# A change to a kernel

A Trainium2 kernel in Tile. Each change is traced through the code before it is run; then its result is given, and at the end why.

## The inputs

From the reference program:

~~~python
D_MODEL = 1024
BATCH = 1
SEQ = 2048
DEPTH = 1
DEC_BATCH = 8
DEC_SEQ = 8
PAST_LEN = 16384
PAGE_SIZE = 128
D_PLE = 256
CONF_WIDTH = D_MODEL // 2
CONF_K = 31
DN_HEADS = 4
DN_HEAD_DIM = 128
DN_WIDTH = DN_HEADS * DN_HEAD_DIM
DN_CONV_K = 4
MIX_WIDTH = CONF_WIDTH + DN_WIDTH
IN_COLS = 2 * CONF_WIDTH + 4 * DN_WIDTH + 2 * DN_HEADS
D_FF = 2816
FFN_CONV_K = 3
CHUNK = 64
EPS = 1e-6
kernel_name = 'hybrid_conformer_gdn_step'
_drawn_inputs = setup_inputs
def setup_inputs(seed: int = 0) -> dict:
    key = jax.random.key(seed)
    ks = jax.random.split(key, 32)
    nrm = lambda k, shape, s=1.0: jax.random.normal(k, shape, jnp.float32) * s
    gain = lambda k, shape: 1.0 + 0.02 * jax.random.normal(k, shape, jnp.float32)
    dt = jnp.exp(jax.random.uniform(ks[20], (DEPTH, DN_HEADS), jnp.float32, np.log(1e-3), np.log(1e-1)))
    return {
        'x_prompt': nrm(ks[0], (BATCH, SEQ, D_MODEL)),
        'x_sample': nrm(ks[1], (DEC_BATCH, DEC_SEQ, D_MODEL)),
        'p_prompt': nrm(ks[2], (DEPTH, BATCH, SEQ, D_PLE)),
        'p_sample': nrm(ks[3], (DEPTH, DEC_BATCH, DEC_SEQ, D_PLE)),
        'state_conf_buf': nrm(ks[4], (DEPTH, DEC_BATCH, CONF_K - 1, CONF_WIDTH), 0.5),
        'state_dn_conv_buf': nrm(ks[5], (DEPTH, DEC_BATCH, DN_CONV_K - 1, 3 * DN_WIDTH)),
        'state_dn_S': nrm(ks[6], (DEPTH, DEC_BATCH, DN_HEADS, DN_HEAD_DIM, DN_HEAD_DIM)),
        'state_ffn_buf': nrm(ks[7], (DEPTH, DEC_BATCH, FFN_CONV_K - 1, 2 * D_FF)),
        'norm_mix_g': gain(ks[8], (DEPTH, D_MODEL)),
        'w_in': nrm(ks[9], (DEPTH, D_MODEL, IN_COLS), D_MODEL ** -0.5),
        'conf_dw_w': nrm(ks[10], (DEPTH, CONF_K, CONF_WIDTH), CONF_K ** -0.5),
        'conf_dw_b': nrm(ks[11], (DEPTH, CONF_WIDTH), 0.01),
        'conf_ln_g': gain(ks[12], (DEPTH, CONF_WIDTH)),
        'conf_ln_b': nrm(ks[13], (DEPTH, CONF_WIDTH), 0.02),
        'dn_conv_w': nrm(ks[14], (DEPTH, DN_CONV_K, 3 * DN_WIDTH), DN_CONV_K ** -0.5),
        'dn_a_log': jnp.log(jax.random.uniform(ks[15], (DEPTH, DN_HEADS), jnp.float32, 1.0, 16.0)),
        'dn_dt_bias': dt + jnp.log(-jnp.expm1(-dt)),
        'dn_norm_g': gain(ks[16], (DEPTH, DN_HEAD_DIM)),
        'w_out': nrm(ks[17], (DEPTH, MIX_WIDTH, D_MODEL), MIX_WIDTH ** -0.5),
        'norm_ffn_g': gain(ks[18], (DEPTH, D_MODEL)),
        'w_up': nrm(ks[19], (DEPTH, D_MODEL, 2 * D_FF), D_MODEL ** -0.5),
        'ffn_conv_w': nrm(ks[21], (DEPTH, FFN_CONV_K, 2 * D_FF), FFN_CONV_K ** -0.5),
        'ffn_conv_b': nrm(ks[22], (DEPTH, 2 * D_FF), 0.01),
        'w_down': nrm(ks[23], (DEPTH, D_FF, D_MODEL), D_FF ** -0.5),
        'w_ple': nrm(ks[24], (DEPTH, D_PLE, D_MODEL), D_PLE ** -0.5),
        'w_ple_gate': nrm(ks[25], (DEPTH, D_MODEL, D_MODEL), D_MODEL ** -0.5),
        'norm_final_g': gain(ks[26], (D_MODEL,)),
    }
def setup_inputs(seed=0):
    import zlib
    import numpy as np
    out = dict(_drawn_inputs(seed))
    spreads = {}
    factors = {'conf_dw_b': 7.29,
     'conf_ln_g': 6.374,
     'conf_ln_b': 7.336,
     'dn_norm_g': 7.175,
     'norm_ffn_g': 2.908,
     'ffn_conv_b': 8.0,
     'norm_final_g': 2.788}
    for name, (base, spread) in spreads.items():
        noise = np.random.default_rng([zlib.crc32(name.encode()), seed]).standard_normal(out[name].shape)
        drawn = base * np.exp(spread * noise) if base else spread * noise
        out[name] = __import__('jax').numpy.asarray(drawn.astype(out[name].dtype))
    for name, factor in factors.items():
        out[name] = (out[name] * factor).astype(out[name].dtype)
    return out
~~~

## The kernel

This version passes the check below. Parts that the changes do not touch are left out, as marked.

~~~python
from contextlib import ExitStack
import concourse.bass as bass
import concourse.tile as tile
from concourse import mybir
from concourse.masks import make_identity
from concourse._compat import with_exitstack
F32 = mybir.dt.float32
F32R = mybir.dt.float32r
I32 = mybir.dt.int32
AF = mybir.ActivationFunctionType
ALU = mybir.AluOpType
PSUM = bass.MemoryType.PSUM
DRAM = bass.MemoryType.DRAM
P = 128
D = 1024
KD = D // P
SEQ = 2048
NSQ = 8
LSQ = 8
NSAM = NSQ * LSQ
H = 4
CW = 512
FT = 22
# ... lines 24 to 26 left out
NTS = (2, 3, 3, 3, 3, 2)
NPASS = len(NTS)
NTM = max(NTS)
NMAX = max(n * P + (NSAM if i == NPASS - 1 else 0) for i, n in enumerate(NTS))
RSQ = 20
# ... lines 32 to 39 stand in the diff
    ctx: ExitStack,
    tc: tile.TileContext,
    x_prompt, x_sample, p_prompt, p_sample, st_conf, st_dn, st_S, st_ffn,
    norm_mix_g, w_in, conf_dw_w, conf_dw_b, conf_ln_g, conf_ln_b, dn_conv_w, dn_a_log, dn_dt_bias,
    dn_norm_g, w_out, norm_ffn_g, w_up, ffn_conv_w, ffn_conv_b, w_down, w_ple, w_ple_gate, norm_final_g,
    y_prompt, y_sample, o_conf_p, o_dn_p, o_S_p, o_ffn_p, o_conf_s, o_dn_s, o_S_s, o_ffn_s,
):
    nc = tc.nc
    V, A, G, T, SY = nc.vector, nc.scalar, nc.gpsimd, nc.tensor, nc.sync
    cpool = ctx.enter_context(tc.tile_pool(name="cpool", bufs=1))
    big = ctx.enter_context(tc.tile_pool(name="big", bufs=1))
    wp = ctx.enter_context(tc.tile_pool(name="wp", bufs=2))
    rp = ctx.enter_context(tc.tile_pool(name="rp", bufs=2))
    dp = ctx.enter_context(tc.tile_pool(name="dp", bufs=2))
    pg = ctx.enter_context(tc.tile_pool(name="pg", bufs=3, space=PSUM))
    pm = ctx.enter_context(tc.tile_pool(name="pm", bufs=2, space=PSUM))
    pd = ctx.enter_context(tc.tile_pool(name="pd", bufs=3, space=PSUM))
    dr = ctx.enter_context(tc.tile_pool(name="dr", bufs=2, space=DRAM))
    hw = ctx.enter_context(tc.tile_pool(name="hw", bufs=1, space=DRAM))
    uid = [0]
    def nm(s):
        uid[0] += 1
        return f"{s}_{uid[0]}"
    def const(shape, dt=F32, name="c"):
        return cpool.tile(shape, dt, tag=name, name=name)
    def bank():
        return pm.tile([P, 512], F32, tag="m", name=nm("m"))
    def dbank():
        return pd.tile([P, 512], F32, tag="d", name=nm("d"))
    def gbank():
        return pg.tile([P, 512], F32, tag="g", name=nm("g"))
    def bc(ap, n, axis):
        s = list(ap.shape)
        s.insert(axis, n)
        return ap.unsqueeze(axis).to_broadcast(s)
    def mm(out, lhsT, rhs, start, stop, skip=True):
        T.matmul(out, lhsT=lhsT, rhs=rhs, start=start, stop=stop, skip_group_check=skip)
    def trn(out, in_):
# ... lines 78 to 84 stand in the diff
        else:
            e.tensor_scalar(out=out, in0=in0, scalar1=s1, scalar2=s2, op0=op0, op1=op1)
    def tt(e, out, a, b, op):
        e.tensor_tensor(out=out, in0=a, in1=b, op=op)
    def act(out, in_, f=AF.Copy, **kw):
        A.activation(out, in_, f, **kw)
    MUL, ADD, SUB, MAX = ALU.mult, ALU.add, ALU.subtract, ALU.max
    ident = const([P, P], name="ident")
# ... lines 93 to 110 left out
    one1 = const([P, P], name="one1")
    V.memset(one1, 1.0)
    def xio(name, shape=(P, D)):
        return wp.tile(list(shape), F32, tag="xio", name=nm(name), bufs=3)
    def raw_tile(name, shape=(P, KD, P)):
        return wp.tile(list(shape), F32, tag="xio", name=nm(name), bufs=3)
    def t_tile(name="t"):
        return rp.tile([P, NMAX], F32, tag="t", name=nm(name), bufs=3)
    def r_tile(tag, w=NMAX, dt=F32):
        return rp.tile([P, w], dt, tag=tag, name=nm(tag), bufs=3)
    def srow_tile():
        return rp.tile([P, NSQ, 38], F32, tag="srow", name=nm("srow"), bufs=2)
    def h_tile(name="h"):
        return rp.tile([P, 512], F32, tag="h", name=nm(name), bufs=2)
    def pair(tag, bufs, dt=F32):
        return dp.tile([P, 2, P], dt, tag=tag, name=nm(tag), bufs=bufs)
    def load_T(name, rows, ncol, dst=None):
        R = sum(r.shape[0] for r in rows)
        nb = ncol // P
# ... lines 130 to 132 left out
        for c0 in range(0, ncol, D):
# ... lines 134 to 148 left out
    W = {}
# ... lines 150 to 167 left out
    cfh = const([P, 4, 30 + NSAM], name="cfh")
# ... lines 169 to 174 left out
    def staged(items, stages, stagger=1):
        st = [dict() for _ in items]
        out = []
        for tick in range((len(items) - 1) * stagger + len(stages)):
            for i, it in enumerate(items):
                k = tick - i * stagger
                if 0 <= k < len(stages):
                    out.append((tick, lambda f=stages[k], a=st[i], it=it: f(a, *it)))
        return out
    def run(thunks):
        for _, f in thunks:
            f()
    def split(src, hi, lo, hi_e="a", lo_e="g"):
        if hi_e == "a":
            act(hi, src)
# ... lines 190 to 196 stand in the diff
        w = w_tile()
        if key in halves:
            SY.dma_start(w.bitcast(F32), halves[key])
        else:
# ... lines 201 to 210 stand in the diff
        return ready.pop(0)
    def cols(w, c):
        return w.rearrange("(k p) c -> p k c", p=P)[:, :, c:c + P]
    def load_w(name, *at):
        key = (name, *at)
        if name == "ba":
            return ba_weights()
        if name == "down":
            nk = min(FG, FT - at[0])
            w = KD // nk * P
            rows = w_down[0, at[0] * P:(at[0] + nk) * P, :].rearrange("(k p) c -> p k c", p=P)
            return wblock(key, rows[:, :, at[1] * w:(at[1] + 1) * w], nk=nk)
        w = dict(w_in=w_in, w_out=w_out, w_up=w_up, w_gate=w_ple_gate)[name][0]
        return wblock(key, cols(w, at[0]), lo_e="v" if name in ("w_in", "w_out") and at[0] // P % 2 else "g")
    def gemm(ps, w, m, nk):
        whi, wlo = w
        mhi, mlo = m
        for k in range(nk):
# ... lines 229 to 237 stand in the diff
            k *= d
        t = dp.tile([P, RSQ if tag == "r" else 4], F32, tag=tag + "t", name=nm("rt"), bufs=2)[:p, :k]
        xh = dp.tile([P, RSQ if tag == "r" else 4], F32, tag=tag + "x", name=nm("rx"), bufs=2)[:p, :k]
        if len(x.shape) == 3:
            t, xh = (a.rearrange("p (i j) -> p i j", j=x.shape[2]) for a in (t, xh))
        ts(V, t.bitcast(I32), x.bitcast(I32), 1, ALU.arith_shift_right)
        ts(V, y.bitcast(I32), t.bitcast(I32), -1.0, MUL, float(0x5F3759DF), ADD)
        ts(V, xh, x, -0.5, MUL)
        for _ in range(3):
# ... lines 247 to 256 left out
    def token_rs(acc, q):
        ps = bank()
        for i, (t, c0, L) in enumerate(q.tiles):
            mm(ps[:L, t:t + 1], acc[:, c0:c0 + L], one1[:, 0:1], i == 0, i == len(q.tiles) - 1)
        v = dp.tile([P, 8], F32, tag="var", name=nm("var"), bufs=2)
        rs = dp.tile([P, 8], F32, tag="rsv", name=nm("rsv"), bufs=2)
# ... lines 263 to 274 left out
        for off, q0, ln in seg(q):
# ... lines 276 to 286 left out
    def make_pass(ip):
        q = Pass()
        q.ip = ip
        q.t0 = sum(NTS[:ip]) * P
        q.nt = NTS[ip]
        q.np = q.nt * P
        q.sam = ip == NPASS - 1
        q.n = q.np + (NSAM if q.sam else 0)
        q.tiles = [(t, t * P, P) for t in range(q.nt)] + ([(q.nt, q.np, NSAM)] if q.sam else [])
        return q
    def load_x(q, c0, L):
        xt = xio("xt")
        SY.dma_start(xt[:L], x_prompt[0, q.t0 + c0:q.t0 + c0 + L, :] if L == P else
# ... lines 300 to 308 stand in the diff
            for half in range(2):
                act(dbank()[:L], s["xt"][:L, half * 512:half * 512 + 512], AF.Square, accum_out=sx[:L, half:half + 1])
            v, rs = (dp.tile([P, 1], F32, tag="sy", name=nm("sy"), bufs=2) for _ in range(2))
            tt(V, v[:L], sx[:L, 0:1], sx[:L, 1:2], ADD)
            ts(V, v[:L], v[:L], 1.0 / D, MUL, EPS, ADD)
            rsqrt(rs[:L], v[:L])
            s["dg"] = dg = dp.tile([P, P], F32, tag="dg", name=nm("dg"), bufs=2)
            ts(V, dg[:L, :L], ident[:L, :L], rs[:L, 0:1], MUL)
        def turn(s, t, c0, L):
            xt = s["xt"]
            for half in range(2):
# ... lines 320 to 322 left out
                act(xt[:, half * 4 * L:(half + 1) * 4 * L], ps[:, :4 * L])
            SY.dma_start(q.xT[:, :, c0:c0 + L], xt[:, 0:KD * L].rearrange("p (b l) -> p b l", l=L))
        def bcast(s, t, c0, L):
            dg = s["dg"]
            ps = dbank()
            mm(ps[:, 0:L], one1[:L, :], dg[:L, :L], True, True)
            s["rb"] = dg[:, 0:L]
# ... lines 330 to 369 stand in the diff
                z.QKs = smb[:, 0:256].rearrange("p (h i) -> p h i", h=H)
                z.Ts = smb[:, 256:512].rearrange("p (h i) -> p h i", h=H)
            z.ssk, z.ssq, z.rk, z.irk = sm("ssk"), sm("ssq"), sm("rk"), sm("irk")
            G.memset(z.ssk, 1.0)
# ... lines 374 to 380 stand in the diff
            G.tensor_copy(row[:, 0:3], dnh[:, j, 0:3])
            if sam:
                G.tensor_copy(srow[:, :, 0:3], dnS[:, j, 4:28].rearrange("p (s r) -> p s r", r=3))
            ps = gbank()
            gemm_w(ps[:, :n], w, q.hT, 0, n)
            to_row(q, row, srow, 3, ps, lambda o, i, *a: act(o, i))
# ... lines 387 to 398 left out
        def dn_tail(j):
            if j < 8:
                y = z.qk[:, 4 + j if j < 4 else j - 4, :]
                ss = z.ssq if j < 4 else z.ssk
                ps = bank()
                sq = t_tile("sq")
                act(sq[:, :n], y[:, :n], AF.Square)
                for t, c0, L in tiles:
                    mm(ps[:L, t:t + 1], sq[:, c0:c0 + L], one1[:, 0:1], t == 0, t == len(tiles) - 1)
                V.tensor_copy(ss[:, 0:nt, j % 4], ps[:, 0:nt])
                if sam:
                    V.tensor_copy(ss[:NSAM, nt:nt + 1, j % 4], ps[:NSAM, nt:nt + 1])
            else:
                h, y = j - 8, z.y
                ps = bank()
                for t in range(nt):
                    trn(ps[:, t * P:(t + 1) * P], y[:, t * P:(t + 1) * P])
                tt(V, z.vtk[:, 0:nt, h * P:(h + 1) * P], ps[:, :nt * P].rearrange("p (t c) -> p t c", c=P),
                   bc(z.irk[:, 0:nt, h], P, 2), MUL)
                if sam:
                    ps = bank()
# ... lines 420 to 426 stand in the diff
            act(th[:, :n], ps[:, :n], AF.Tanh, scale=0.5)
# ... lines 428 to 437 stand in the diff
                for g in range(2):
                    SY.dma_start(st[:120, g], st_conf[0, 4 * g:4 * g + 4, :, b * P:(b + 1) * P].rearrange(
# ... lines 440 to 450 stand in the diff
            act(th[:, :n], pt[:, :n], AF.Tanh, scale=0.5)
            def put(o, i, off, ln):
                a = th[:, off:off + ln]
                stt(V, o, sv(a) if len(o.shape) == 3 else a, 1.0, i, ADD, MUL)
            to_row(q, row, srow, 30, z.pv, put)
            G.tensor_copy(cfh[:, b, 0:30], row[:, np_:np_ + 30])
            if sam:
                G.tensor_copy(sv(cfh[:, b, 30:30 + NSAM]), srow[:, :, 30:38])
        def conf_sam(b, t0):
            cfS, row, srow = W["cf"], z.rows[:, b, :], sr[b]
            ys = sv(row[:, 30 + np_:30 + n])
            win = raw_tile("win", (P, 4, NSQ, 31))
            for t in range(4):
                tt(V, win[:, t], srow[:, :, t0 + t:t0 + t + 31], bc(cfS[:, b, 0:31], NSQ, 1), MUL)
            V.tensor_reduce(out=ys[:, :, t0:t0 + 4].rearrange("p s t -> p t s"), in_=win,
                            axis=mybir.AxisListType.X, op=ADD)
            if t0:
                ts(V, row[:, 30 + np_:30 + n], row[:, 30 + np_:30 + n], cfS[:, b, 31:32], ADD)
        accs = {}
        def conv(b, t0, t1):
            cfS, row = W["cf"], z.rows[:, b, :]
            if t0 == 0:
                accs[b] = rp.tile([P, NMAX], F32, tag="cacc", name=nm("cacc"), bufs=1)[:, 0:np_]
            acc, o = accs[b], row[:, 30:30 + np_]
            for tap in range(t0, t1):
                w = cfS[:, b, tap:tap + 1]
                i, d = row[:, tap:tap + np_], o if tap == 30 else acc
# ... lines 478 to 491 stand in the diff
            G.memset(bt, 0.0)
            for t, c0, L in tiles:
                trn(ps[:L, t * 16:(t + 1) * 16], basb[:, c0:c0 + L])
# ... lines 495 to 502 stand in the diff
            xx = sm("xx")
            tt(V, xx, ba[:, :, 4:8], bc(W["dtb"], NG, 1), ADD)
            yy = sm("yy")
            ts(V, yy, xx, -1.0, MUL)
            tt(V, yy, yy, xx, MAX)
            act(yy, yy, AF.Exp, scale=-1.0)
            z.xx, z.yy = xx, yy
        def soft():
            xx, yy = z.xx, z.yy
            s1 = sm("s1")
            ts(V, s1, yy, 2.0, ADD)
            V.reciprocal(s1, s1)
# ... lines 515 to 530 stand in the diff
            grhs = flat(gg[:, 0:nt, :])
# ... lines 532 to 538 stand in the diff
                tt(V, gsel, bc(seqm, H, 2), bc(gg[:NSAM, nt, :], NSQ, 1), MUL)
                ps = bank()
                gs = gg[:NSAM, nt, :]
                mm(ps[:NSAM, 0:4], Us, gs, True, False)
                mm(ps[:NSAM, 4:8], Ls, gs, False, True)
                z.egs = dp.tile([NSAM, 2, H], F32, tag="egs", name=nm("egs"), bufs=1)
# ... lines 545 to 550 left out
        def k_norm(h0):
            def u(a):
                return a[:, :, h0:h0 + 2]
            ssk, rk, be, nb, irk, eg = z.ssk, z.rk, z.be, z.nb, z.irk, z.eg
            ts(V, u(ssk), u(ssk), EPS, ADD)
            rsqrt(u(rk), u(ssk))
            tt(V, u(be), u(be), u(rk), MUL)
            stt(V, u(nb), u(be), -1.0, u(rk), MUL, MUL)
            ts(V, u(be)[:, 0:nt], u(be)[:, 0:nt], -1.0, MUL)
            tt(V, u(irk), u(ssk), u(rk), MUL)
            tt(V, u(eg[:, 1]), u(eg[:, 1]), u(rk)[:, 0:nt], MUL)
            if sam:
                tt(V, z.egs[:, 1, h0:h0 + 2], z.egs[:, 1, h0:h0 + 2], rk[:NSAM, nt, h0:h0 + 2], MUL)
# ... lines 564 to 583 left out
        def gram_q(s, t, c0, L, h0, um, lm, nm_o, qk_o):
# ... lines 585 to 590 left out
        def q_decay(s, t, c0, L, h0, um, lm, nm_o, qk_o):
            pv = dbank()[:, 0:2 * P].rearrange("p (h i) -> p h i", h=2)
# ... lines 593 to 596 left out
            tt(V, qd, qd, de[:, :, :L], MUL)
        units = [[(t, c0, L, h0, Um, Lm, lambda t=t: NM(t), lambda t=t: QK(t)) for t, c0, L in tiles[:nt]]
                 for h0 in (0, 2)]
        def inv_begin():
            scr = dr.tile([4, NH, B, B], F32, tag="scr", name=nm("scr"))
            for b in range(4):
# ... lines 603 to 609 stand in the diff
            for hf in range(2):
                SY.dma_start(z.Ab[hf * 64:hf * 64 + 4 * NH], scr.rearrange("b q j i -> (b q) j i"))
            z.Tb = Tb = zf[:, B * B:B * B + B * 16].rearrange("p (i c) -> p i c", c=16)
            G.memset(Tb, 0.0)
            for hf in range(2):
                G.affine_select(out=Tb[hf * 64:(hf + 1) * 64], in_=Tb[hf * 64:(hf + 1) * 64],
                                compare_op=ALU.not_equal, fill=1.0, base=-16 * hf, pattern=[[1, B], [-1, 16]],
                                channel_multiplier=0)
        def inv_step(j):
            w = min(j + 1, 16)
            m = B - 1 - j
            tv = t_tile("tv")[:, 0:m * w].rearrange("p (i c) -> p i c", c=w)
            tt(V, tv, bc(z.Ab[:, j, j + 1:B], w, 2), bc(z.Tb[:, j, 0:w], m, 1), MUL)
            tt(V, z.Tb[:, j + 1:B, 0:w], z.Tb[:, j + 1:B, 0:w], tv, ADD)
        def inv_end():
# ... lines 625 to 629 left out
        def q_norm():
# ... lines 631 to 674 left out
        def inv_b(s, t, c0, hp, full=False):
# ... lines 676 to 726 left out
        sums, last = {}, {}
# ... lines 728 to 831 left out
        def ln_a(s, tl):
# ... lines 833 to 835 left out
            for i, (t, c0, _) in enumerate(tl):
# ... lines 837 to 839 left out
                st = dp.tile([P, 6], F32, tag="st", name=nm("st"), bufs=2)
# ... lines 841 to 849 left out
        def ln_b(s, tl):
# ... lines 851 to 855 left out
        def swish(b):
            cfS, y = W["cf"], q.cc[:, b, 0:n]
            th = t_tile()
            act(th[:, :n], y, AF.Tanh, scale=cfS[:, b, 32:33], bias=cfS[:, b, 33:34])
            act(y, y, AF.Identity, scale=cfS[:, b, 32:33], bias=cfS[:, b, 33:34])
            stt(V, y, th[:, :n], 1.0, y, ADD, MUL)
# ... lines 862 to 927 stand in the diff
                q.mx = big.tile([P, 2, KD, NMAX], F32R, tag="H1", name=nm("mx"))
            src = q.cc[:, b, 0:q.n] if b < 4 else q.zs[:, b - 4, 0:q.n]
            split(src, q.mx[:, 0, b, 0:q.n], q.mx[:, 1, b, 0:q.n], "a", "g" if b % 3 == 0 else "v")
        return [((), lambda b=b: part(b)) for b in range(KD)]
    def units_w(q):
        n = q.n
        def proj(ob):
            if ob == 0:
                q.X = big.tile([P, KD, NMAX], F32, tag="X", name=nm("X"), bufs=2)
                SY.dma_start(q.X[:, :, 0:n], q.xT)
# ... lines 938 to 944 stand in the diff
        return [((("w_out", ob * P),), lambda ob=ob: proj(ob)) for ob in range(KD)]
    def units_norm(q):
        n = q.n
# ... lines 948 to 964 stand in the diff
        z = {}
        def begin():
            z["f"] = big.tile([P, 2 * FG * 2 * NMAX], F32R, tag="F", name=nm("fbuf"))
            if sam:
                z["st"] = big.tile([P, 2 * FT, 2 * NSQ], F32, tag="zs", name=nm("fst"))
                load_T("fst", [st_ffn[0].rearrange("s r c -> (s r) c")], 2 * DFF, z["st"])
        def half(col):
            ffS = W["ff"]
            w = get()
            y = r_tile("y")
            row = r_tile("row", NMAX + 3)
            srow = srow_tile() if sam else None
            G.tensor_copy(row[:, 0:2], ffh[:, col, 0:2])
# ... lines 978 to 984 stand in the diff
            if sam:
                G.tensor_copy(ffh[:, col, 2:18].rearrange("p (s r) -> p s r", r=2), srow[:, :, 8:10])
            for tap in (1, 0):
                for o, i in taps(q, y, row, srow, tap):
                    stt(V, o, i, ffS[:, col, tap:tap + 1], o, MUL, ADD)
# ... lines 990 to 996 left out
        def val(f, slot, j):
            y = half(FT + f)
            tt(V, y[:, :n], y[:, :n], z["g"][:, :n], MUL)
            split(y[:, :n], ff_ap(slot, 0, j, 0, n), ff_ap(slot, 1, j, 0, n))
        def down(nk, slot, i):
# ... lines 1002 to 1008 stand in the diff
                tt(V, xs, xs, ps[:, :n], ADD)
        out.append(((), begin))
        pend = []
        for g0 in range(0, FT, FG):
            slot = (g0 // FG) % 2
            nk = min(FG, FT - g0)
# ... lines 1015 to 1021 left out
    def units_x2(q):
        def part(b):
            if b == 0:
                q.x2 = big.tile([P, 2, KD, NMAX], F32R, tag="H2", name=nm("x2"))
            split(q.X[:, b, 0:q.n], q.x2[:, 0, b, 0:q.n], q.x2[:, 1, b, 0:q.n], "a", "v" if b % 2 else "g")
        def pT():
            q.pT = big.tile([P, 2, 2, NMAX], F32R, tag="zs", name=nm("pT"))
# ... lines 1029 to 1038 left out
    def units_l(q):
        n = q.n
        def ple(ob):
            if ob == 0:
                q.acc2 = rp.tile([P, NMAX], F32, tag="acc", name=nm("acc"), bufs=1)
            praw = r_tile("row", NMAX + 3)[:, 0:2 * P].rearrange("p (k c) -> p k c", c=P)
            SY.dma_start(praw, cols(w_ple[0], ob * P))
            ph, pl = (r_tile("y", NMAX, F32R)[:, 0:2 * P].rearrange("p (k c) -> p k c", c=P) for _ in range(2))
            split(praw, ph, pl)
            w = get()
            pp = bank()
# ... lines 1050 to 1056 stand in the diff
            xs = q.X[:, ob, 0:n]
            stt(V, xs, th[:, :n], 0.5, xs, MUL, ADD)
            add_sq(q.acc2[:, :n], xs, ob == 0)
            ts(V, xs, xs, gains[:, ob, 2:3], MUL)
# ... lines 1061 to 1073 left out
    def store_T(src, R, nb, outs):
        for b0 in range(0, nb, 8):
            k = min(8, nb - b0)
            st = xio("so")
# ... lines 1078 to 1088 left out
        st = xio("so", (P, CW))
        ps = bank()
# ... lines 1091 to 1099 left out
    def ba_weights():
        w = w_tile()
        bah = w[:, 0]
# ... lines 1103 to 1110 left out
        halves["ba"] = hw.tile([P, KD, P], F32, tag="halves_ba", name="halves_ba")
        SY.dma_start(halves["ba"], bah.bitcast(F32))
        return bah, None
    def merge(front, back):
        out, k = [], 0
        for i, u in enumerate(front):
            out.append(u)
            while k < len(back) and back[k][0] * len(front) <= i + 1:
                out.append(back[k][1:])
                k += 1
        return out + [u[1:] for u in back[k:]]
    ps_ = [make_pass(ip) for ip in range(NPASS)]
    def small():
        load_small()
        for name, src in (("dtb", dn_dt_bias), ("nea", dn_a_log)):
            W[name] = load_bcast(name, src)
        act(W["nea"], W["nea"], AF.Exp)
# ... lines 1128 to 1136 stand in the diff
        w = units_w(q)
# ... lines 1138 to 1152 stand in the diff
            plan += merge(units_f(q), back)
    for keys, _ in plan:
        stream.extend(keys)
    for _, f in plan:
# ... lines 1157 to 1163 left out
def kernel(**inputs):
# ... lines 1165 to 1171 left out
    for name in _INS:
        a = _np.ascontiguousarray(inputs[name])
        arrays[f"in_{name}_dram"] = a
        args.append(nc.dram_tensor(f"in_{name}_dram", a.shape, _mybir.dt.from_np(a.dtype), kind="ExternalInput").ap())
    for i, shape in enumerate(_OUTS):
        args.append(nc.dram_tensor(f"out_{i}_dram", shape, _mybir.dt.float32, kind="ExternalOutput").ap())
# ... lines 1178 to 1181 left out
~~~

## The check

Each version is built for the chip and then run in the instruction-level simulator with its race detector on. The run must end, and the outputs must be finite and agree with the reference within bounds. A version can fail by a data race, a semaphore race, a deadlock, NaN or inf, wrong values, a read of memory that it has not written, or a refusal by the build. The simulator fills memory that was never written with NaN and refuses most reads of bytes that still belong to an earlier tile. Tile gives a tile its slot at its first write; tiles of one tag take their slots in the order in which the code first writes them, while other ready work may be reordered; a deadlock over slots is found when the kernel is built. The race detector takes semaphore waits and drains, with what follows from them, as order. Queue order serves between TensorE's matmuls and transposes, except in the row-tile case below; on another engine it does not order a compute instruction's write after an earlier compute instruction's read, whatever the distance. It also counts as data races, when nothing orders them, two engines on one PSUM bank and 32-partition quadrant, reads included; two matmuls from different row tiles of one tiling mode into one bank and quadrant; and two Pool instructions in which different Q7 cores both read or both write the same 16 partitions, the cores being counted from each operand's start partition. A wait on an engine's compute instruction covers its earlier compute instructions. Most reads of SBUF or PSUM bytes last written under another tensor's name are refused, padding included.

## Change 1, to the kernel above

~~~diff
--- before.py
+++ after.py
@@ -32,8 +32,7 @@
 OFF = 9
 ZB = 3
 STAG = (1, 1)
-SAM0 = 0
-SAMD = 1
+LIVE = ("ssk", "ssq", "rk", "irk", "be", "gg", "nb", "xx", "yy")
 B = 32
 @with_exitstack
 def step_kernel(
@@ -78,7 +77,7 @@
         k = in_.shape[0]
         T.transpose(out, in_, ident[:k, :k])
     def stt(e, out, in0, scalar, in1, op0, op1):
-        e.scalar_tensor_tensor(out=out, in0=in0, scalar=scalar, in1=in1, op0=op0, op1=op1)
+        return e.scalar_tensor_tensor(out=out, in0=in0, scalar=scalar, in1=in1, op0=op0, op1=op1)
     def ts(e, out, in0, s1, op0, s2=None, op1=None):
         if op1 is None:
             e.tensor_scalar(out=out, in0=in0, scalar1=s1, scalar2=None, op0=op0)
@@ -190,7 +189,7 @@
         else:
             V.tensor_copy(hi, src)
         tt(G if lo_e == "g" else V, lo, src, hi.bitcast(F32), SUB)
-    halves = {}
+    halves, seen = {}, set()
     def w_tile():
         return wp.tile([P, 2, KD, P], F32R, tag="w", name=nm("w"), bufs=3)
     def wblock(key, src, hi_e="a", lo_e="g", nk=KD):
@@ -201,10 +200,14 @@
             raw = raw_tile("raw")
             SY.dma_start(raw if nk == KD else raw.rearrange("p (k o) c -> p k (o c)", k=nk), src)
             split(raw, w[:, 0], w[:, 1], hi_e, lo_e)
+            if key[0] in ("w_up", "down") and key not in seen and (key[1] // P + key[-1]) % 2:
+                seen.add(key)
+                return w[:, 0], w[:, 1]
             halves[key] = hw.tile([P, 2, KD, P], F32, tag=nm("halves"), name=nm("halves"))
             SY.dma_start(halves[key], w.bitcast(F32))
         return w[:, 0], w[:, 1]
-    stream, ready = [], []
+    stream, ready, hold = [], [], {}
+    alone = {("w_in", c + b * P) for c in (0, CW) for b in (3, 0)}
     def get():
         while len(ready) < 3 and stream:
             ready.append(load_w(*stream.pop(0)))
@@ -229,9 +232,11 @@
             mm(ps, whi(k), mhi(k), k == 0, False, skip=False)
             mm(ps, whi(k), mlo(k), False, False, skip=False)
             mm(ps, wlo(k), mhi(k), False, k == nk - 1, skip=False)
+    def halfs(a):
+        return a[:, 0], a[:, 1]
     def gemm_w(ps, w, hT, c0, cw):
         gemm(ps, (lambda k: w[0][:, k, :], lambda k: w[1][:, k, :]),
-             (lambda k: hT[:, 0, k, c0:c0 + cw], lambda k: hT[:, 1, k, c0:c0 + cw]), KD)
+             (lambda k: hT[0][:, k, c0:c0 + cw], lambda k: hT[1][:, k, c0:c0 + cw]), KD)
     def rsqrt(y, x, tag="r"):
         p, k = x.shape[0], 1
         for d in x.shape[1:]:
@@ -300,9 +305,9 @@
                      x_sample.rearrange("s t d -> (s t) d"))
         return xt
     def units_a(q):
-        q.xT = dr.tile([P, KD, q.n], F32, tag="xT", name=nm("xT"), bufs=2)
-        st = [dict() for _ in q.tiles]
         def fetch(s, t, c0, L):
+            if t == 0:
+                q.xT = dr.tile([P, KD, q.n], F32, tag="xT", name=nm("xT"), bufs=2)
             s["xt"] = load_x(q, c0, L)
         def stats(s, t, c0, L):
             sx = dp.tile([P, 2], F32, tag="sq1", name=nm("sx"), bufs=2)
@@ -330,40 +335,66 @@
             act(s["rb"], ps[:, 0:L])
         def scale(s, t, c0, L):
             if t == 0:
-                q.hT = big.tile([P, 2, KD, NMAX], F32R, tag="H1", name=nm("hT"))
+                if q.ip == 0:
+                    q.hT = halfs(big.tile([P, 2, KD, q.n], F32R, tag="H1", name=nm("hT")))
+                elif q.ip == 1:
+                    q.hT = [big.tile([P, KD, NMAX], F32R, tag="X", name=nm("hT"), bufs=2) for _ in range(2)]
+                else:
+                    q.hT = halfs(big.tile([P, 2, KD, NMAX], F32R, tag="H1", name=nm("hT")))
             for half in range(2):
                 bs = slice(half * 4, half * 4 + 4)
                 hv = h_tile()[:, :4 * L].rearrange("p (j l) -> p j l", j=4)
                 for j in range(4):
                     k = half * 4 + j
                     stt(V, hv[:, j], s["xt"][:, k * L:(k + 1) * L], gains[:, k, 0:1], s["rb"], MUL, MUL)
-                split(hv, q.hT[:, 0, bs, c0:c0 + L], q.hT[:, 1, bs, c0:c0 + L], "a", "v" if half else "g")
+                split(hv, q.hT[0][:, bs, c0:c0 + L], q.hT[1][:, bs, c0:c0 + L], "a", "v" if half else "g")
         return [((), f) for _, f in staged([a for a in q.tiles], [fetch, stats, turn, bcast, scale], 2)]
-    def units_b(q, g0, g1):
+    def units_b(q, pl):
         tiles, sam, n, np_, nt = q.tiles, q.sam, q.n, q.np, q.nt
         NG = NTM + 1
         NH = nt * H
-        RW = NMAX + 30
+        first, second = q.ip == 0, q.ip == 1
+        NX = n if first else NMAX
+        RW = NX + 30
         out = []
+        def take(key):
+            if second and key in hold:
+                return hold.pop(key)
+            w = get()
+            if first and key not in alone:
+                hold[key] = w
+            return w
         def add(place, f, *keys):
             out.append((place, keys, f))
         class St:
             pass
         z = St()
         def sm(tag, last=H):
-            return dp.tile([P, NG, last], F32, tag=tag, name=nm(tag), bufs=1)
+            return dp.tile([P, NG, last], F32, tag=tag, name=nm(tag), bufs=2 if tag in LIVE else 1)
         def flat(ap):
             return ap.rearrange("p t h -> p (t h)")
         def begin():
-            H2 = big.tile([P, 8 * NMAX + NTM * 512 + 4 * RW], F32, tag="H2", name=nm("H2"))
-            o1, o2 = 8 * NMAX, 8 * NMAX + NTM * 512
-            z.qk = H2[:, 0:o1].rearrange("p (b n) -> p b n", n=NMAX)
+            o1 = 8 * NX
+            o2 = o1 + (nt if first else NTM) * 512
+            o3 = o2 + 4 * RW
+            if first:
+                H2 = big.tile([P, 2 * KD * NMAX], F32, tag="hT2", name=nm("H2"))
+                o4 = o3 + nt * H * B
+                z.Tc = H2[:, o3:o4].rearrange("p (q i) -> p q i", i=B)
+                z.zs = H2[:, o4:o4 + H * NX].rearrange("p (h n) -> p h n", n=NX)
+                z.zf = H2[:, o4:]
+                z.DT = big.tile([P, 2, nt, H, P], F32, tag="F", name=nm("DT"))
+            else:
+                H2 = big.tile([P, 8 * NMAX + NTM * 512 + 4 * RW], F32, tag="H2", name=nm("H2"))
+                z.DT = big.tile([P, 2, NTM, H, P], F32, tag="DT", name=nm("DT"))
+                z.Tc = big.tile([P, NTM * H, B], F32, tag="Tc", name=nm("Tc"))
+                z.zs = big.tile([P, H, NMAX], F32, tag="zs", name=nm("zs"))
+                z.zf = z.zs.rearrange("p h n -> p (h n)")
+            q.zs = z.zs
+            z.qk = H2[:, 0:o1].rearrange("p (b n) -> p b n", n=NX)
             z.vtk = H2[:, o1:o2].rearrange("p (t c) -> p t c", c=512)
-            z.rows = H2[:, o2:o2 + 4 * RW].rearrange("p (b n) -> p b n", n=RW)
+            z.rows = H2[:, o2:o3].rearrange("p (b n) -> p b n", n=RW)
             q.cc = z.rows[:, :, 30:RW]
-            z.DT = big.tile([P, 2, NTM, H, P], F32, tag="DT", name=nm("DT"))
-            z.Tc = big.tile([P, NTM * H, B], F32, tag="Tc", name=nm("Tc"))
-            q.zs = z.zs = big.tile([P, H, NMAX], F32, tag="zs", name=nm("zs"))
             if sam:
                 z.vts = h_tile("vts")[:NSAM]
                 smb = h_tile("smb")[:NSAM]
@@ -374,7 +405,7 @@
             G.memset(z.ssq, 1.0)
         def dn_block(j):
             dnS, qk = W["dn"], z.qk
-            w = get()
+            w = take(("w_in", D + j * P))
             row = r_tile("row", NMAX + 3)
             y = qk[:, 4 + j if j < 4 else j - 4, :] if j < 8 else r_tile("y")
             srow = srow_tile() if sam else None
@@ -420,7 +451,7 @@
                     trn(ps[:NSAM, :P], y[:, np_:n])
                     ts(V, z.vts[:, h * P:(h + 1) * P], ps[:NSAM, :P], z.irk[:NSAM, nt, h:h + 1], MUL)
         def z_block(h):
-            w = get()
+            w = take(("w_in", 2560 + h * P))
             ps = gbank()
             gemm_w(ps[:, :n], w, q.hT, 0, n)
             th = t_tile()
@@ -428,10 +459,8 @@
             stt(V, z.zs[:, h, 0:n], th[:, :n], 1.0, ps[:, :n], ADD, MUL)
         sr = {}
         def conf_val(b):
-            wv = get()
-            row = z.rows[:, b, :]
+            wv = take(("w_in", b * P))
             srow = sr[b] = srow_tile() if sam else None
-            G.tensor_copy(row[:, 0:30], cfh[:, b, 0:30])
             if sam:
                 ps = bank()
                 st = raw_tile("cst", (P, 2, P))
@@ -440,11 +469,12 @@
                         "s r c -> (s r) c"))
                     trn(ps[:, g * 120:(g + 1) * 120], st[:120, g])
                 ts(V, srow[:, :, 0:30], ps[:, 0:240].rearrange("p (s r) -> p s r", r=30), 2.0, MUL)
-            z.pv = gbank()
+            z.pv = dbank() if second and ("w_in", b * P) not in alone else gbank()
             gemm_w(z.pv[:, :n], wv, q.hT, 0, n)
         def conf_gate(b):
             row, srow = z.rows[:, b, :], sr[b]
-            wg = get()
+            G.tensor_copy(row[:, 0:30], cfh[:, b, 0:30])
+            wg = take(("w_in", CW + b * P))
             pt = gbank()
             gemm_w(pt[:, :n], wg, q.hT, 0, n)
             th = t_tile()
@@ -478,14 +508,14 @@
                 if tap == 0:
                     act(d, i, AF.Identity, scale=w, bias=cfS[:, b, 31:32])
                 else:
-                    stt(V, d, i, w, acc, MUL, ADD)
+                    tc.keep_in_program_order(stt(V, d, i, w, acc, MUL, ADD))
         def ba():
-            bah = get()[0]
+            bah = take(("ba",))[0]
             basb = r_tile("y")[:16]
             ps = gbank()
             for k in range(KD):
-                mm(ps[:, :n], bah[:, k, :], q.hT[:, 0, k, 0:n], k == 0, False, skip=False)
-                mm(ps[:, :n], bah[:, k, :], q.hT[:, 1, k, 0:n], False, k == KD - 1, skip=False)
+                mm(ps[:, :n], bah[:, k, :], q.hT[0][:, k, 0:n], k == 0, False, skip=False)
+                mm(ps[:, :n], bah[:, k, :], q.hT[1][:, k, 0:n], False, k == KD - 1, skip=False)
             act(basb[:, :n], ps[:16, :n])
             ps = bank()
             bt = dp.tile([P, NG, 16], F32, tag="bt", name=nm("bt"), bufs=1)
@@ -495,8 +525,8 @@
             V.tensor_copy(bt[:, 0:nt, :], ps[:, :nt * 16].rearrange("p (t c) -> p t c", c=16))
             if sam:
                 V.tensor_copy(bt[:NSAM, nt, :], ps[:NSAM, nt * 16:(nt + 1) * 16])
-            ba = sm("ba", 8)
-            tt(V, ba, bt[:, :, 0:8], bt[:, :, 8:16], ADD)
+            ba = bt[:, :, 0:8]
+            tt(V, ba, ba, bt[:, :, 8:16], ADD)
             z.be = be = sm("be")
             act(be, ba[:, :, 0:4], AF.Tanh, scale=0.5)
             ts(V, be, be, 0.5, MUL, 0.5, ADD)
@@ -515,16 +545,16 @@
             tt(V, s1, s1, yy, MUL)
             s2 = sm("s2")
             tt(V, s2, s1, s1, MUL)
-            pl = sm("pl")
-            ts(V, pl, s2, 2.0 / 15, MUL, 2.0 / 13, ADD)
+            po = sm("pl")
+            ts(V, po, s2, 2.0 / 15, MUL, 2.0 / 13, ADD)
             for d in (11, 9, 7, 5, 3, 1):
-                tt(V, pl, pl, s2, MUL)
-                ts(V, pl, pl, 2.0 / d, ADD)
-            tt(V, pl, pl, s1, MUL)
+                tt(V, po, po, s2, MUL)
+                ts(V, po, po, 2.0 / d, ADD)
+            tt(V, po, po, s1, MUL)
             ts(V, xx, xx, 0.0, MAX)
-            tt(V, pl, pl, xx, ADD)
+            tt(V, po, po, xx, ADD)
             z.gg = sm("gg")
-            tt(V, z.gg, pl, bc(W["nea"], NG, 1), MUL)
+            tt(V, z.gg, po, bc(W["nea"], NG, 1), MUL)
         def eg_unit():
             gg = z.gg
             ps = bank()
@@ -532,7 +562,7 @@
             mm(ps[:, 0:NH], Um, grhs, True, False)
             mm(ps[:, NH:2 * NH], Lm, grhs, False, False)
             mm(ps[:, 2 * NH:3 * NH], one1, grhs, False, True)
-            z.eg = dp.tile([P, 3, nt, H], F32, tag="eg", name=nm("eg"), bufs=1)
+            z.eg = dp.tile([P, 3, nt, H], F32, tag="eg", name=nm("eg"), bufs=2)
             act(z.eg.rearrange("p a t h -> p (a t h)"), ps[:, 0:3 * NH], AF.Exp)
             if sam:
                 gsel = dp.tile([NSAM, NSQ, H], F32, tag="gsel", name=nm("gsel"), bufs=1)
@@ -603,7 +633,7 @@
                 SY.dma_start(scr[b].rearrange("q j i -> j q i"),
                              z.DT[b * B:(b + 1) * B, 0, 0:nt].rearrange("p t h i -> p (t h) i")[
                                  :, :, b * B:(b + 1) * B])
-            zf = z.zs.rearrange("p h n -> p (h n)")
+            zf = big.tile([P, B * B + B * 16], F32, tag="H1", name=nm("zf")) if second else z.zf
             z.Ab = zf[:, 0:B * B].rearrange("p (j i) -> p j i", i=B)
             if 4 * NH < 64:
                 G.memset(z.Ab, 0.0)
@@ -862,66 +892,112 @@
         def spread(thunks, p0, p1):
             for i, f in enumerate(thunks):
                 add(p0 + (p1 - p0) * i / max(len(thunks), 1), f[1] if isinstance(f, tuple) else f)
-        seq = [("cv", 3), ("cg", 3), ("dn", 4), ("cv", 0), ("cg", 0), ("dn", 5), ("dn", 6), ("cv", 1), ("cg", 1),
-               ("dn", 7), ("cv", 2), ("cg", 2)] + [("dn", j) for j in (0, 1, 2, 3, 8, 9, 10, 11)] + [
-                   ("z", h) for h in range(H)]
-        dg = (g1 - g0) / len(seq)
-        at = {}
-        add(g0 - 0.02, begin)
-        add(g0 - 0.019, ba, ("ba",))
-        add(g0 + 0.01, soft)
-        add(g0 + 0.03, eg_unit)
-        for i, (what, j) in enumerate(seq):
-            p = g0 + dg * i
-            at[what, j] = p
+        def keys(*key):
+            return () if second and key not in alone else (key,)
+        add(pl.begin, begin)
+        add(pl.at["ba", 0], ba, *keys("ba"))
+        add(pl.soft, soft)
+        add(pl.eg, eg_unit)
+        for (what, j), p in pl.at.items():
             if what == "cv":
-                add(p, lambda j=j: conf_val(j), ("w_in", j * P))
+                add(p, lambda j=j: conf_val(j), *keys("w_in", j * P))
             elif what == "cg":
-                add(p, lambda j=j: conf_gate(j), ("w_in", CW + j * P))
+                add(p, lambda j=j: conf_gate(j), *keys("w_in", CW + j * P))
             elif what == "dn":
-                add(p, lambda j=j: dn_block(j), ("w_in", D + j * P))
-                add(p + 0.9 * dg, lambda j=j: dn_tail(j))
-            else:
-                add(p, lambda j=j: z_block(j), ("w_in", 2560 + j * P))
-        spread(staged(units[0] + units[1], [decay]), g0 + 0.05, at["dn", 5])
-        for i, j in enumerate((5, 7)):
-            add(at["dn", j] + 1.3 * dg, lambda i=i: k_norm(2 * i))
-            spread(staged(units[i], [gram_k]), at["dn", j] + 1.6 * dg, at["dn", j] + 2.6 * dg)
-        pi = at["dn", 7] + 2.7 * dg
-        add(pi, inv_begin)
-        steps = [lambda j=j: inv_step(j) for j in range(B - 1)]
-        spread(steps, pi + 0.03, pi + 0.15)
-        add(pi + 0.151, inv_end)
-        for i, j in enumerate((1, 3)):
-            spread(staged(units[i], [gram_q]), at["dn", j] + 1.6 * dg, at["dn", j] + 2.6 * dg)
-        add(at["dn", 3] + 2.7 * dg, q_norm)
-        p = at["cg", 3] + dg
-        cw = (0.86 - p) / 4
-        for b in (3, 0, 1, 2):
-            p = max(p, at["cg", b] + dg)
-            e = p + cw
-            spread([lambda b=b, t=t: conv(b, t, min(t + 2, 31)) for t in range(0, 31, 2)], p, e)
+                add(p, lambda j=j: dn_block(j), *keys("w_in", D + j * P))
+                add(p + pl.tail, lambda j=j: dn_tail(j))
+            elif what == "z":
+                add(p, lambda j=j: z_block(j), *keys("w_in", 2560 + j * P))
+        spread(staged(units[0] + units[1], [decay]), *pl.decay)
+        for i in range(2):
+            add(pl.k_norm[i], lambda i=i: k_norm(2 * i))
+            spread(staged(units[i], [gram_k]), *pl.gram_k[i])
+            spread(staged(units[i], [gram_q]), *pl.gram_q[i])
+        add(pl.inv[0], inv_begin)
+        spread([lambda j=j: inv_step(j) for j in range(B - 1)], pl.inv[1], pl.inv[2])
+        add(pl.inv[2] + 0.001, inv_end)
+        add(pl.q_norm, q_norm)
+        for b, p0, p1 in pl.conv:
+            spread([lambda b=b, t=t: conv(b, t, min(t + 2, 31)) for t in range(0, 31, 2)], p0, p1)
             if sam:
-                spread([lambda b=b, t=t: conf_sam(b, t) for t in (0, 4)], p, p + 0.05)
-            p = e
+                spread([lambda b=b, t=t: conf_sam(b, t) for t in (0, 4)], p0, p0 + 0.05)
         todo = [(t, c0, hp) for t, c0, L in tiles[:nt] for hp in range(2)]
         it_i = staged(todo, [inv_a, inv_b, inv_c, inv_d, inv_f], STAG[0])
         it_s = [(k + OFF, f) for k, f in staged(todo, [resid, v_new, state, out_a, out_b], STAG[1])]
         it = it_i + it_s
-        i0 = max(g1 + 0.01, pi + 0.19)
         if sam:
-            p = at["dn", 3] + 2.8 * dg
+            p = pl.smp
             spread([smp_begin] + staged(smp_tiles, [decay, gram_k, gram_q, q_decay]) + [smp_out], p, p + 0.10)
             add(p + 0.14, smp_inv)
             it += [(k + 8, f) for k, f in staged([(h,) for h in range(H)],
                                                  [smp_a, smp_b, smp_c, smp_d, smp_e, smp_f, smp_g], 3)]
         it.sort(key=lambda x: x[0])
-        spread(it, i0, 0.965)
+        spread(it, *pl.scan)
         items = [(tiles[0:2],)] + ([(tiles[2:nt],)] if nt > 2 else []) + ([(tiles[nt:],)] if sam else [])
-        spread(staged(items, [ln_a, ln_b]), 0.87, 0.92)
-        spread([lambda b=b: swish(b) for b in range(4)], 0.925, 0.96)
+        spread(staged(items, [ln_a, ln_b]), *pl.ln)
+        spread([lambda b=b: swish(b) for b in range(4)], *pl.swish)
         out.sort(key=lambda u: u[0])
         return out
+    class Places:
+        pass
+    def usual_places(g0, g1):
+        pl = Places()
+        seq = [("cv", 3), ("cg", 3), ("dn", 4), ("cv", 0), ("cg", 0), ("dn", 5), ("dn", 6), ("cv", 1), ("cg", 1),
+               ("dn", 7), ("cv", 2), ("cg", 2)] + [("dn", j) for j in (0, 1, 2, 3, 8, 9, 10, 11)] + [
+                   ("z", h) for h in range(H)]
+        dg = (g1 - g0) / len(seq)
+        pl.begin = g0 - 0.02
+        pl.at = {("ba", 0): g0 - 0.019}
+        pl.at.update({k: g0 + dg * i for i, k in enumerate(seq)})
+        dn = [pl.at["dn", j] for j in range(12)]
+        pl.tail = 0.9 * dg
+        pl.soft, pl.eg = g0 + 0.01, g0 + 0.03
+        pl.decay = (g0 + 0.05, dn[5])
+        pl.k_norm = [dn[j] + 1.3 * dg for j in (5, 7)]
+        pl.gram_k = [(dn[j] + 1.6 * dg, dn[j] + 2.6 * dg) for j in (5, 7)]
+        pl.gram_q = [(dn[j] + 1.6 * dg, dn[j] + 2.6 * dg) for j in (1, 3)]
+        pi = dn[7] + 2.7 * dg
+        pl.inv = (pi, pi + 0.03, pi + 0.15)
+        pl.q_norm = dn[3] + 2.7 * dg
+        p = pl.at["cg", 3] + dg
+        cuts = [p + (0.86 - p) * x for x in (0, 0.2, 0.42, 0.70, 1.0)]
+        pl.conv = [(b, max(cuts[i], pl.at["cg", b] + dg), cuts[i + 1]) for i, b in enumerate((3, 0, 1, 2))]
+        pl.smp = dn[3] + 2.8 * dg
+        pl.scan = (max(g1 + 0.01, pi + 0.19), 0.965)
+        pl.ln, pl.swish = (0.87, 0.92), (0.925, 0.96)
+        return pl
+    def joint_places(second):
+        pl = Places()
+        seq = [("ba", 0)] + [("dn", j) for j in (4, 5, 6, 7)] + [("cv", 1), ("cg", 1)] + [
+            ("dn", j) for j in (8, 9, 10, 11)] + [("cv", 2), ("cg", 2)] + [("dn", j) for j in (0, 1, 2, 3)] + [
+                ("z", h) for h in range(H)]
+        own = [("cv", 3), ("cg", 3), ("cv", 0), ("cg", 0)]
+        lag = 0.4 if second else 0.0
+        pl.at = {k: 4 + i + lag for i, k in enumerate(seq)}
+        pl.at.update(zip(own, (25, 26, 27, 28) if second else (0, 1, 2, 3)))
+        pl.begin = 3.8 if second else -0.5
+        pl.tail = 0.9
+        pl.soft, pl.eg = 5.5 + lag / 2, 6.0 + lag / 2
+        pl.k_norm = [7.3 + lag, 9.2 + lag]
+        if second:
+            pl.decay = (100.0, 100.07)
+            pl.gram_k = [(100.03, 100.09), (100.09, 100.14)]
+            pl.gram_q = [(100.16, 100.22), (100.22, 100.28)]
+            pl.inv = (100.145, 100.18, 100.32)
+            pl.q_norm = 100.3
+            pl.conv = [(b, 100.14 + 0.17 * i, 100.31 + 0.17 * i) for i, b in enumerate((1, 2, 3, 0))]
+            pl.scan = (100.36, 100.965)
+            pl.ln, pl.swish = (100.85, 100.91), (100.915, 100.95)
+        else:
+            pl.decay = (6.3, 8.5)
+            pl.gram_k = [(7.6, 8.6), (9.5, 10.5)]
+            pl.inv = (10.7, 11.7, 16.5)
+            pl.gram_q = [(19.6, 20.6), (21.6, 22.6)]
+            pl.q_norm = 22.7
+            pl.conv = [(3, 2.0, 7.0), (0, 7.0, 12.0), (1, 12.0, 17.0), (2, 17.0, 22.0)]
+            pl.scan = (17.6, 27.5)
+            pl.ln, pl.swish = (22.3, 25.0), (25.0, 26.5)
+        return pl
     def units_mx(q):
         def part(b):
             if b == 0:
@@ -938,7 +1014,7 @@
                 q.acc = rp.tile([P, NMAX], F32, tag="acc", name=nm("acc"), bufs=1)
             w = get()
             ps = gbank()
-            gemm_w(ps[:, :n], w, q.mx, 0, n)
+            gemm_w(ps[:, :n], w, halfs(q.mx), 0, n)
             xs = q.X[:, ob, 0:n]
             tt(V, xs, xs, ps[:, :n], ADD)
             add_sq(q.acc[:, :n], xs, ob == 0)
@@ -948,17 +1024,19 @@
         def stats():
             q.hT2 = big.tile([P, 2, KD, NMAX], F32R, tag="hT2", name=nm("hT2"))
             rs = token_rs(q.acc, q)
-            ps = bank()
+            q.dgs = []
+            for t, c0, L in q.tiles:
+                q.dgs.append(dp.tile([P, P], F32, tag="Zt", name=nm("dg"), bufs=ZB))
+                ts(V, q.dgs[-1][:L, :L], ident[:L, :L], rs[:L, t:t + 1], MUL)
+        def spread_rs():
+            q.nps = ps = bank()
             for i, (t, c0, L) in enumerate(q.tiles):
-                dg = dp.tile([P, P], F32, tag="Zt", name=nm("dg"), bufs=ZB)
-                ts(V, dg[:L, :L], ident[:L, :L], rs[:L, t:t + 1], MUL)
-                mm(ps[:, c0:c0 + L], one1[:L, :], dg[:L, :L], i == 0, i == len(q.tiles) - 1)
-            q.nps = ps
+                mm(ps[:, c0:c0 + L], one1[:L, :], q.dgs[i][:L, :L], i == 0, i == len(q.tiles) - 1)
         def part(b):
             h = h_tile()
             stt(V, h[:, :n], q.X[:, b, 0:n], gains[:, b, 1:2], q.nps[:, :n], MUL, MUL)
             split(h[:, :n], q.hT2[:, 0, b, 0:n], q.hT2[:, 1, b, 0:n], "a", "v" if b % 2 else "g")
-        return [((), stats)] + [((), lambda b=b: part(b)) for b in range(KD)]
+        return [((), stats), ((), spread_rs)] + [((), lambda b=b: part(b)) for b in range(KD)]
     def units_f(q):
         n, np_, sam = q.n, q.np, q.sam
         out = []
@@ -978,7 +1056,7 @@
             if sam:
                 G.tensor_copy(srow[:, :, 0:2], z["st"][:, col, :].rearrange("p (s r) -> p s r", r=2))
             ps = gbank()
-            gemm_w(ps[:, :n], w, q.hT2, 0, n)
+            gemm_w(ps[:, :n], w, halfs(q.hT2), 0, n)
             to_row(q, row, srow, 2, ps, lambda o, i, *a: act(o, i))
             act(y[:, :n], ps[:, :n], AF.Identity, scale=ffS[:, col, 2:3], bias=ffS[:, col, 3:4])
             G.tensor_copy(ffh[:, col, 0:2], row[:, np_:np_ + 2])
@@ -1002,7 +1080,7 @@
             w = get()
             m = KD // nk
             for o in range(m):
-                ps = gbank()
+                ps = bank() if q.ip == 0 and o % 2 else gbank()
                 gemm(ps[:, :n], (lambda k: w[0][:, k * m + o, :], lambda k: w[1][:, k * m + o, :]),
                      (lambda k: ff_ap(slot, 0, k, 0, n), lambda k: ff_ap(slot, 1, k, 0, n)), nk)
                 xs = q.X[:, i * m + o, 0:n]
@@ -1050,7 +1128,7 @@
             gemm(pp[:, :n], (lambda k: ph[:, k, :], lambda k: pl[:, k, :]),
                  (lambda k: q.pT[:, 0, k, 0:n], lambda k: q.pT[:, 1, k, 0:n]), 2)
             ps = gbank()
-            gemm_w(ps[:, :n], w, q.x2, 0, n)
+            gemm_w(ps[:, :n], w, halfs(q.x2), 0, n)
             th = t_tile()
             act(th[:, :n], ps[:, :n], AF.Tanh, scale=0.5)
             stt(V, th[:, :n], th[:, :n], 1.0, pp[:, :n], ADD, MUL)
@@ -1128,9 +1206,12 @@
         ts(V, W["nea"], W["nea"], -1.0, MUL)
     def even(units, p0, p1):
         return [(p0 + (p1 - p0) * i / len(units), *u) for i, u in enumerate(units)]
-    first = ps_[0]
-    plan = units_a(first) + [((), small)]
-    plan += [u[1:] for u in units_b(first, 0.10, 0.62)] + [((), load_ffn)] + units_mx(first)
+    u0, u1 = units_b(ps_[0], joint_places(False)), units_b(ps_[1], joint_places(True))
+    joint = u0 + [u for u in u1 if u[0] < 49] + even(units_a(ps_[1]), 0.1, 3.8) + [(1.6, (), small)]
+    um = units_mx(ps_[0])
+    joint += even(um[0:4], 26.6, 27.4) + even(um[4:8], 27.6, 28.4) + [(22.8, (), load_ffn)]
+    joint.sort(key=lambda u: u[0])
+    plan = units_a(ps_[0]) + [u[1:] for u in joint]
     for ip, q in enumerate(ps_):
         prev = ps_[ip - 1] if ip else None
         nxt = None if q.sam else ps_[ip + 1]
@@ -1138,15 +1219,20 @@
         if prev is not None:
             x2 = units_x2(prev)
             w = [u for i in range(KD) for u in (w[i], x2[i])] + x2[KD:]
-        plan += w + units_norm(q)
-        ua = units_a(nxt) if nxt is not None else []
+        nr = units_norm(q)
         if prev is not None:
-            plan += merge(units_l(prev), even(ua, 0.0, 0.75))
+            ua = units_a(nxt) if nxt is not None else []
+            lu = units_l(prev)
+            plan += w + [nr[0], lu[0], nr[1], lu[1]] + nr[2:] + merge(lu[2:], even(ua, 0.0, 0.75))
+        else:
+            own = [u[1:] for u in u1 if 100 <= u[0] < 100.14 and not u[1]]
+            k = len(own) // 2
+            plan += w + nr[0:1] + own[:k] + nr[1:2] + own[k:] + nr[2:]
         if q.sam:
             plan += [((), store_mix)] + units_f(q) + [((), store_ffn)] + units_x2(q) + units_l(q)
         else:
-            back = even(ua, 0.01, 0.20) if prev is None else []
-            back += units_b(nxt, *((0.23, 0.66) if prev is None else (0.04, 0.55)))
+            back = [(u[0] - 100, *u[1:]) for u in u1 if u[0] >= 100.14] if prev is None else units_b(
+                nxt, usual_places(0.04, 0.55))
             um = units_mx(nxt)
             back += even(um[0:4], 0.962, 0.975) + even(um[4:8], 0.985, 1.0)
             back.sort(key=lambda u: u[0])
~~~

### Trace

**Step 1. The hunks, in order.**
- Constants: `SAM0` and `SAMD` go; `LIVE` lists nine small tags.
- `stt` returns its instruction.
- `halves, seen`: half of the `w_up` and `down` keys are not saved on their first load.
- `hold` and `alone` let pass 1 reuse weight tiles (tag `w`, bufs=3).
- `gemm_w` takes a pair of tiles through `halfs`.
- `units_a`: `q.xT` is created in `fetch`; `hT` goes to `H1` (pass 0), two `X` tiles (pass 1), `H1` (later).
- `units_b`: pass 0's buffers move into tags `hT2` and `F`; `sm` and `eg` get two slots; `ba` works in place in `bt`; pass 1's `zf` is an `H1` tile; `pv` may use a `d` bank.
- `conf_gate` now copies the `cfh` history; `conv` calls `tc.keep_in_program_order`.
- Placement becomes `usual_places` and `joint_places`.
- `units_norm` splits `stats`; `down` alternates `m` and `g` banks in pass 0; the final plan is rebuilt.

**Step 2. Shared weights: can three `w` slots jam or be overwritten?** `joint_places` puts the shared blocks at 4, 5, ..., 24 for pass 0 and 0.4 later for pass 1. First trip: `ba` at 4 calls `get`, then pass 1 pops `hold` at 4.4. The next `get` is at 5; it emits the load three blocks ahead, after both readers of the old tile. Middle: `cv 1` at 9 and 9.4, `cg 1` at 10 and 10.4. Last: `z 3` at 24 and 24.4. The unshared keys {384, 0, 896, 512} load at 0 to 3 and again at 25 to 28. `keys` omits stream entries exactly where `take` pops, so stream order agrees with `get` order. No load waits for a reader that itself needs a later load.

**Step 3. `seen`.** For `("w_up", c)`, `key[-1]` is a multiple of 128, so the parity is that of c/128. A skipped key returns its freshly split tile. On its second load `key not in seen` is false and the halves are saved. A DRAM half is therefore read only after `halves[key]` exists.

**Step 4. Pass 0's buffer in tag `hT2`: do the pieces fit?** `NX` = 256, `nt` = 2. o1 = 2048, o2 = 3072, o3 = 3072 + 4·286 = 4216, o4 = 4216 + 256 = 4472. `zs` ends at 5496; the tile holds 2·8·384 = 6144. `zf` has 1672 elements and needs 1024 + 512 = 1536. `zf` overlaps `zs`, so does a z block overwrite the inverse? `inv_end` is at 16.501 and `z 0` at 21, so no. All bytes share one tile name. `hT2` is next written by `part` of `units_norm`, after `units_mx(ps_[0])` has read `cc` and `zs`.

**Step 5. Pass 1's inverse.** Its z blocks are finished before 100, so sharing `zs` would destroy them; `if second` gives a separate `H1` tile. `4 * NH` = 48 is below 64, so `G.memset(z.Ab, 0.0)` covers the unused rows, and `Tb` is memset whole. The `H1` sequence is hT0 (last read at 24), mx0 (26.6, read by `units_w`), zf1 (0.145 to 0.321), mx1 (0.962), hT2. Each begins after the former's last reader in code order.

**Step 6. `X`, `F` and `DT`.** Pass 1's two `hT` tiles fill both `X` slots until `cg 0` at 28; `q.X` of pass 0 comes in `units_w`, after the joint plan. Pass 0's `DT` in `F` has its last scan thunk at 17.6 + 39·0.2475 = 27.25; `fbuf` comes later. Pass 1's `zs`, `H2` and `DT` remain live through `units_f` of pass 0, but `x2` and `pT` are created only in the next round.

**Step 7. Small tiles under two passes.** `ssk`, `be`, `eg`, `gg` and the other live ones have two slots. `bt`, `s1`, `s2` and `pl` have one; their uses begin and end inside `ba()` or `soft()`, at 4 against 4.4 and 5.5 against 5.7. `bt` is memset, and the in-place add reads columns 8:16 and rewrites 0:8 element by element. Renaming to `po` avoids the parameter `pl`.

**Step 8. Data order for pass 0.** Tails of `dn 4, 5` are at 5.9 and 6.9, `k_norm[0]` at 7.3, gram at 7.6 and 8.1 after decays at 6.3 and 6.85. The second pair: tails 7.9 and 8.9, norm 9.2, gram 9.5. For q: `dn 0..3` at 17 to 20, gram from 19.6 and 21.6, `q_norm` at 22.7. The scan's first `out_a` is thunk 26, at 24.04, and `out_b` is thunk 30, at 25.03; `z 3` is at 24. `conv 2` ends at 21.7, `ln` starts at 22.3, `swish` ends before 26.5, mx begins at 26.6.

**Step 9. Data order for pass 1.** Its tails at 6.3 and 7.3 precede `k_norm` at 7.7; 8.3 and 9.3 precede 9.6. Six decays run from 100 to 100.058; the h0=0 ones end at 100.023, before gram at 100.03. Gram ends before 100.14, so `own` takes it all, and `inv_begin` is at 100.145. Convolutions start at exactly 100.14, which `>=` keeps. Nothing falls between 49 and 100.

**Step 10. History and early constants.** Pass 0's `conf_gate(1)` writes `cfh` at 10, pass 1 copies it at 10.4; for block 3 the times are 1 and 26. The move into the gate prevents the `cv` at 9.4 from copying too early. `small` runs at 1.6; the first `W["cf"]` use is `conv` at 2.0, and the blocks at 0 and 1 use no `W`.

**Step 11. PSUM slots.** Between 9 and 10.4 pass 0 holds one `g` bank, pass 1 one `d` bank, and the gates take another `g`. Two `d` banks remain for gram. After the `stats` split, up to three `Zt` tiles are held, equal to `ZB` = 3 in the passing kernel; `ple(1)` takes one `m` bank beside `q.nps`, within two. The bodies of decay and gram are left out, so their banks are not counted.

**Step 12. `xio` and `srow`.** In `units_a` each x tile lives from tick 2i to 2i+4, and item 0's `scale` precedes item 2's `fetch`: two live, one slot for raw weights. In the last pass `srow` (bufs=2) is shared by `cv` and `dn`. `conf_sam(0)` moves from 0.277 to 0.238, `conf_sam(1)` from 0.471 to 0.409 and `conf_sam(2)` from 0.665 to 0.627, so holds get shorter.

**Step 13. `keep_in_program_order`.** Its argument is a real instruction because `stt` returns one. What else it constrains is not printed, and the Trainium skill does not say. Constrained convs depend on rows already gated: in pass 2, `conv 0` starts at 0.238, after `cg 0` at 0.125.

**Step 14. Space.** `H1`, `hT2` and `X` do not grow; second slots add 9·64 + 160 bytes, and tag `ba` goes. The total cannot be formed.

**Step 15. Forecast.** No printed line leads to a fault. The riskiest new access is pass 0's `zf` over `zs`, closed by `pl.inv` ending at 16.5 against z blocks from 21. What remains is slot pressure in omitted bodies and the ordering call. A pass is expected.

Verdict before the run: it passes the check (chance of passing: 74 in 100).

### Result

The version passed the check. It also gave the right result on a Trainium2 chip.

## Why change 1 passed

A near version deadlocked:

~~~text
DeadlockException: Deadlock detected!
Tile var_1436_8239 (needed by I-8241, InstMemset from kernel.py::268) is waiting for a slot of tag 'var' of pool 'dp' (bufs=2); all of that tag's slots are held by var_1293_7590, var_608_3598.
Tile X_563_3315 (needed by I-3316, InstDMACopy from kernel.py::1013) is waiting for a slot of tag 'X' of pool 'big' (bufs=2); all of that tag's slots are held by hT_80_417, hT_81_418.
Tile bt_2359_13819 (needed by I-13820, InstMemset from kernel.py::522) is waiting for a slot of tag 'bt' of pool 'dp' (bufs=1); all of that tag's slots are held by bt_1463_8354.
[cut]
~~~

From that version to this one:

~~~diff
--- before.py
+++ after.py
@@ -509,5 +509,5 @@
                     act(d, i, AF.Identity, scale=w, bias=cfS[:, b, 31:32])
                 else:
-                    stt(V, d, i, w, acc, MUL, ADD)
+                    tc.keep_in_program_order(stt(V, d, i, w, acc, MUL, ADD))
         def ba():
             bah = take(("ba",))[0]
@@ -975,5 +975,5 @@
         lag = 0.4 if second else 0.0
         pl.at = {k: 4 + i + lag for i, k in enumerate(seq)}
-        pl.at.update(zip(own, (25, 26, 50, 51) if second else (0, 1, 2, 3)))
+        pl.at.update(zip(own, (25, 26, 27, 28) if second else (0, 1, 2, 3)))
         pl.begin = 3.8 if second else -0.5
         pl.tail = 0.9
@@ -986,5 +986,5 @@
             pl.inv = (100.145, 100.18, 100.32)
             pl.q_norm = 100.3
-            pl.conv = [(b, 100.01 + 0.2 * i, 100.21 + 0.2 * i) for i, b in enumerate((1, 2, 3, 0))]
+            pl.conv = [(b, 100.14 + 0.17 * i, 100.31 + 0.17 * i) for i, b in enumerate((1, 2, 3, 0))]
             pl.scan = (100.36, 100.965)
             pl.ln, pl.swish = (100.85, 100.91), (100.915, 100.95)
@@ -1226,10 +1226,11 @@
             plan += w + [nr[0], lu[0], nr[1], lu[1]] + nr[2:] + merge(lu[2:], even(ua, 0.0, 0.75))
         else:
-            own = [u[1:] for u in u1 if 49 < u[0] < 100]
-            plan += w + [nr[0], own[0], nr[1]] + own[1:] + nr[2:]
+            own = [u[1:] for u in u1 if 100 <= u[0] < 100.14 and not u[1]]
+            k = len(own) // 2
+            plan += w + nr[0:1] + own[:k] + nr[1:2] + own[k:] + nr[2:]
         if q.sam:
             plan += [((), store_mix)] + units_f(q) + [((), store_ffn)] + units_x2(q) + units_l(q)
         else:
-            back = [(u[0] - 100, *u[1:]) for u in u1 if u[0] >= 100] if prev is None else units_b(
+            back = [(u[0] - 100, *u[1:]) for u in u1 if u[0] >= 100.14] if prev is None else units_b(
                 nxt, usual_places(0.04, 0.55))
             um = units_mx(nxt)
~~~

The easiest break was pool tag `X` with bufs=2. Pass 1's `hT` fills both slots, and pass 0's `q.X` needs one at `ob == 0` in `units_w`. The rule, from the code and the message: a slot frees only after the last access to its tile, so unless another slot of the tag can come free, no access to that tile may depend on the tile that waits for the slot.

Here `(25, 26, 27, 28) if second` puts pass 1's last `hT` readers, `conf_val(0)` and `conf_gate(0)`, into the joint plan, ahead of `plan += w + nr[0:1]`. The slots then free before `q.X`.

The near version had 50 and 51 there, and `own` placed those two units after `w` and `nr[0]`. Its message says `X_563_3315` waits while `hT_80_417, hT_81_418` hold both slots, which matches. The cycle likely closes through PSUM: eight `proj` units use `gbank()` with bufs=3, their adds wait for `q.X`, and block 0, also on `gbank()`, comes after them. The `var` and `bt` waits are likely knock-on.

That version got no program; this one passed the simulator and also gave the right result on a chip.

The trace in hindsight. The forecast was right. Step 6 decided it: both `X` slots stay filled "until `cg 0` at 28" and `q.X` follows the joint plan. One false step, 2: `get` "emits the load three blocks ahead". With `len(ready) < 3` and one popped, the get at 5 loads the block of place 7, two ahead; the slot it takes is still that of place 4, whose readers at 4 and 4.4 are emitted. Step 15 called `zf` over `zs` the riskiest access; the near run points to `X`. Steps 11, 13 and 14 rested on left-out bodies, an unprinted call and an unformed total; the pass settles these for the build and the simulator.

To carry over. When a change lends a tag's slots to tiles of another pass, list the last reader of each borrowed tile and check that it comes in the plan before the first write of the tag's next tile, and depends on nothing that waits for that tile.
